# A change to a kernel

A Trainium2 kernel in Tile for eight cores. Each change is traced through the code before it is run; then its result is given, and at the end why.

## The reference

~~~python
import jax, jax.numpy as jnp
from jax import lax
import numpy as np
D_MODEL = 2048
BATCH = 1
SEQ = 512
DEPTH = 1
CHUNK = 64
D_MIX = D_MODEL
D_CONV = D_MIX // 2
CONV_GROUPS = 8
CONV_WIDTH = 3
D_GLA_V = D_MIX - D_CONV
GLA_HEADS = 4
GLA_DV = D_GLA_V // GLA_HEADS
GLA_DK = GLA_DV // 2
D_GLA_K = GLA_HEADS * GLA_DK
GATE_RANK = 16
GATE_NORMALIZER = 16.0
D_FF = 4 * D_MODEL
EPS = 1e-6
IN_SIZES = (D_CONV, D_CONV, D_CONV, D_GLA_K, D_GLA_K, D_GLA_V, D_GLA_V, GATE_RANK)
D_IN = sum(IN_SIZES)
kernel_name = "hymba_conv_gla_sqrelu_block"
def rmsnorm(x, g):
    xf = x.astype(jnp.float32)
    y = xf * lax.rsqrt(jnp.mean(xf * xf, axis=-1, keepdims=True) + EPS)
    return (y * g.astype(jnp.float32)).astype(x.dtype)
def group_rms(x, groups):
    xf = x.astype(jnp.float32).reshape(x.shape[:-1] + (groups, x.shape[-1] // groups))
    xf = xf * lax.rsqrt(jnp.mean(xf * xf, axis=-1, keepdims=True) + EPS)
    return xf.reshape(x.shape)
def short_conv_mixer(b_gate, c_gate, h, conv_w, conv_g):
    seq = h.shape[1]
    u = c_gate * h
    up = jnp.pad(u, ((0, 0), (CONV_WIDTH - 1, 0), (0, 0)))
    conv = sum(up[:, k:k + seq, :] * conv_w[:, k] for k in range(CONV_WIDTH))
    y = b_gate * conv
    return (group_rms(y, CONV_GROUPS) * conv_g.astype(jnp.float32)).astype(h.dtype)
def gla_chunk_causal(q, k, v, log_a):
    bsz, seq, nh, dk = q.shape
    dv = v.shape[-1]
    nc = seq // CHUNK
    f32 = jnp.float32
    q = q.astype(f32).reshape(bsz, nc, CHUNK, nh, dk) * (dk ** -0.5)
    k = k.astype(f32).reshape(bsz, nc, CHUNK, nh, dk)
    v = v.astype(f32).reshape(bsz, nc, CHUNK, nh, dv)
    la = log_a.astype(f32).reshape(bsz, nc, CHUNK, nh, dk)
    b_cum = jnp.cumsum(la, axis=2)
    b_end = b_cum[:, :, -1:]
    k_dec = k * jnp.exp(b_end - b_cum)
    kv = jnp.einsum('bnshk,bnshv->bnhkv', k_dec, v)
    decay = jnp.exp(b_end[:, :, 0])
    def step(state, xs):
        q_c, dec_c, kv_c = xs
        state = dec_c[..., None] * state + kv_c
        o_c = jnp.einsum('bthk,bhkv->bthv', q_c, state)
        return state, o_c
    s0 = jnp.zeros((bsz, nh, dk, dv), f32)
    xs = (jnp.moveaxis(q, 1, 0), jnp.moveaxis(decay, 1, 0), jnp.moveaxis(kv, 1, 0))
    _, o = lax.scan(step, s0, xs)
    return jnp.moveaxis(o, 0, 1).reshape(bsz, seq, nh, dv)
def setup_float32(seed: int = 0) -> dict:
    key = jax.random.key(0)
    ks = jax.random.split(key, 14)
    f32 = jnp.float32
    nrm = lambda k, shape, s: jax.random.normal(k, shape, f32) * s
    gain = lambda k, shape: 1.0 + 0.02 * jax.random.normal(k, shape, f32)
    return {
        "x": jax.random.normal(ks[0], (BATCH, SEQ, D_MODEL), f32),
        "norm1_g": gain(ks[1], (DEPTH, D_MODEL)),
        "w_in": nrm(ks[2], (DEPTH, D_MODEL, D_IN), D_MODEL ** -0.5),
        "w_gate_up": nrm(ks[3], (DEPTH, GATE_RANK, D_GLA_K), GATE_RANK ** -0.5),
        "b_gate": nrm(ks[4], (DEPTH, D_GLA_K), 0.1),
        "conv_w": nrm(ks[5], (DEPTH, D_CONV, CONV_WIDTH), CONV_WIDTH ** -0.5),
        "conv_norm_g": gain(ks[6], (DEPTH, D_CONV)),
        "gla_norm_g": gain(ks[7], (DEPTH, GLA_DV)),
        "w_out": nrm(ks[8], (DEPTH, D_MIX, D_MODEL), D_MIX ** -0.5),
        "norm2_g": gain(ks[9], (DEPTH, D_MODEL)),
        "w_ff1": nrm(ks[10], (DEPTH, D_MODEL, D_FF), D_MODEL ** -0.5),
        "w_ff2": nrm(ks[11], (DEPTH, D_FF, D_MODEL), D_FF ** -0.5),
        "norm_f_g": gain(ks[12], (D_MODEL,)),
    }
def reference_float32(x, norm1_g, w_in, w_gate_up, b_gate, conv_w, conv_norm_g, gla_norm_g,
              w_out, norm2_g, w_ff1, w_ff2, norm_f_g):
    bsz, seq, _ = x.shape
    split_at = [int(i) for i in np.cumsum(IN_SIZES)[:-1]]
    for l in range(DEPTH):
        u = rmsnorm(x, norm1_g[l])
        z = u @ w_in[l]
        cb, cc, ch, q, k, v, og, a_low = jnp.split(z, split_at, axis=-1)
        y_conv = short_conv_mixer(cb, cc, ch, conv_w[l], conv_norm_g[l])
        log_a = jax.nn.log_sigmoid(a_low @ w_gate_up[l] + b_gate[l]) / GATE_NORMALIZER
        o = gla_chunk_causal(q.reshape(bsz, seq, GLA_HEADS, GLA_DK),
                             k.reshape(bsz, seq, GLA_HEADS, GLA_DK),
                             v.reshape(bsz, seq, GLA_HEADS, GLA_DV),
                             log_a.reshape(bsz, seq, GLA_HEADS, GLA_DK))
        o = o * lax.rsqrt(jnp.mean(o * o, axis=-1, keepdims=True) + EPS)
        o = o * gla_norm_g[l].astype(jnp.float32) * jax.nn.silu(
            og.astype(jnp.float32).reshape(bsz, seq, GLA_HEADS, GLA_DV))
        y_gla = o.reshape(bsz, seq, D_GLA_V).astype(x.dtype)
        y = jnp.concatenate([y_conv, y_gla], axis=-1)
        x = x + y @ w_out[l]
        h = rmsnorm(x, norm2_g[l])
        x = x + jnp.square(jax.nn.relu(h @ w_ff1[l])) @ w_ff2[l]
    return rmsnorm(x, norm_f_g)
_drawn_inputs = setup_float32
def setup_float32(seed=0):
    import zlib
    import numpy as np
    out = dict(_drawn_inputs(seed))
    spreads = {}
    factors = {'b_gate': 3.608,
     'conv_norm_g': 4.672,
     'gla_norm_g': 7.89,
     'norm2_g': 3.511,
     'norm_f_g': 2.913}
    for name, (base, spread) in spreads.items():
        noise = np.random.default_rng([zlib.crc32(name.encode()), seed]).standard_normal(out[name].shape)
        drawn = base * np.exp(spread * noise) if base else spread * noise
        out[name] = __import__('jax').numpy.asarray(drawn.astype(out[name].dtype))
    for name, factor in factors.items():
        out[name] = (out[name] * factor).astype(out[name].dtype)
    return out
def setup_inputs():
    return {k: jnp.asarray(v).astype(jnp.bfloat16) for k, v in setup_float32(0).items()}
def reference(**inputs):
    out = reference_float32(**{k: v.astype(jnp.float32) for k, v in inputs.items()})
    return jax.tree.map(lambda v: v.astype(jnp.bfloat16), out)
~~~

## The kernel

This version passes the check below. Lines that stand in the diff are not repeated here, as marked.

~~~python
import math
from concourse import mybir
import concourse.bass as bass
C8 = ("core_a", "core_b", "hbm")
C4 = ("core_b", "hbm")
BF = mybir.dt.bfloat16
F32 = mybir.dt.float32
ACT = mybir.ActivationFunctionType
OP = mybir.AluOpType
EPS = 1e-6
def input_shard_spec():
    return {
        "w_gate_up": (None, None, C4),
        "b_gate": (None, C4),
        "conv_w": (None, C4, None),
        "conv_norm_g": (None, C4),
# ... lines 17 to 23 stand in the diff
    out = outs[0]
    groups = [list(range(8))]
    x = ins["x"][0]
    w_in = ins["w_in"][0].rearrange("(k p) n -> p k n", p=128)
    pid = nc.sync.partition_id()
    pid_v = nc.vector.partition_id()
    with tc.sbuf_pool(name="sb", bufs=1) as sb, tc.sbuf_pool(name="wk", bufs=2) as wk, tc.tile_pool(
        name="ps", bufs=1, space=bass.MemoryType.PSUM
    ) as pp:
        def bank(tag, bufs, dt=F32, n=512):
            return pp.tile([128, n], dt, name=tag, tag=tag, bufs=bufs)
# ... lines 35 to 41 stand in the diff
        w_a = sb.tile([128, 16, 32], BF, name="w_a")
        vec = sb.tile([22, 128], BF, name="vec")
# ... lines 44 to 56 stand in the diff
        hi = pid // 4
        nc.gpsimd.memset(w_a[:], 0.0)
        nc.gpsimd.memset(wg[:], 0.0)
        ldx(0)
        ldx(1)
        nc.sync.dma_start(out=vec[0:16, :], in_=ins["norm1_g"][0].rearrange("(k p) -> k p", p=128))
        nc.sync.dma_start(out=vec[16:18, :], in_=ins["norm2_g"][0].rearrange("(k p) -> k p", p=128))
        nc.sync.dma_start(out=vec[18:20, :], in_=ins["conv_norm_g"][0].rearrange("(k p) -> k p", p=128))
        nc.sync.dma_start(out=vec[20:22, :], in_=ins["gla_norm_g"][0].rearrange("(k p) -> k p", p=128))
        ldw(w_v, 4096 - hi * 3072 + (pid % 4) * 256, 256)
        ldw(w_qk[:, 1], 3584 - hi * 1408 + (pid % 4) * (hi * 128 + 128), 128)
        nc.sync.dma_start(out=w_a[:, :, 0:16], in_=w_in[:, :, 6144:6160])
        ldx(2)
        ldx(3)
        for j in range(4):
            nc.sync.dma_start(out=wg[32 * j : 32 * j + 16, :], in_=ins["w_gate_up"][0])
        nc.sync.dma_start(out=bg[:], in_=ins["b_gate"][:, :])
        nc.sync.dma_start(out=cw_b[:], in_=ins["conv_w"][0].rearrange("(m p) k -> p m k", p=128))
        ldw(w_qk[:, 0], 3072 - hi * 1024 + (pid % 4) * (hi * 128 + 128), 128)
        ldw(w_og, 5120 - hi * 5120 + (pid % 4) * 256, 256)
        wo_v = ins["w_out"][0].rearrange("(k p) n -> p k n", p=128)
        bulk = []
        def ldb(out, in_):
            d = nc.sync.dma_start(out=out, in_=in_)
            if len(bulk) >= 2:
                after(d, bulk[-2])
            bulk.append(d)
            return d
        def after(d, e):
            tc.add_manual_dep(
                d.ins,
                e.ins.name,
# ... lines 89 to 119 stand in the diff
        ones_b = sb.tile([1, 128], BF, name="ones_b")
        g = nc.gpsimd
        def fill_where_zero(t, pattern, base, cm, fill, n):
            g.affine_select(
                out=t, in_=t, pattern=pattern, base=base, channel_multiplier=cm, compare_op=OP.not_equal, fill=fill
            )
        g.memset(identz[:], 0.0)
        fill_where_zero(ident[:], [[-1, 128]], 0, 1, 1.0, 128)
        g.memset(epst[:], EPS)
        g.memset(ones_m[:], 1.0 / 128)
        g.memset(tri[:], 1.0 / 16)
        g.affine_select(
            out=tri[:], in_=tri[:], pattern=[[-1, 128]], base=0, channel_multiplier=1, compare_op=OP.is_gt, fill=0.0
        )
        g.memset(tri[64:128, 0:64], 0.0)
        g.memset(blk[:], 0.0)
        g.memset(blk[0:64, 0:1], 1.0 / 16)
        g.memset(blk[64:128, 1:2], 1.0 / 16)
# ... lines 138 to 158 stand in the diff
        nc.vector.memset(wz[:], 0.0)
        wps = bank("sm", 4)
        for _ in range(22):
            nc.tensor.matmul(wps[:, 0:256], wz[:, 0:128], wz[:], start=True, stop=True)
        wout = sb.tile([128, 1], F32, name="wout")
        nc.vector.tensor_copy(out=wout[:], in_=wps[:, 0:1])
        vps = bank("sm", 4, BF, 1024)
        nc.tensor.transpose(vps[:, 0:22], vec[:, :], ident[0:22, 0:22])
        nc.vector.tensor_copy(out=cols[:], in_=vps[:, 0:22])
        g1c = cols[:, 0:16]
        def rs(dst, src, scale, bias=0.0):
# ... lines 170 to 178 stand in the diff
            nc.vector.scalar_tensor_tensor(
                out=junk[:, 1088:],
                in0=xs[i][:, 1088:],
                scalar=1.0,
                in1=xs[i][:, 1088:],
                op0=OP.mult,
                op1=OP.mult,
                accum_out=sb_[:],
            )
            nc.vector.tensor_tensor(out=ss[:], in0=ss[:], in1=sb_[:], op=OP.add)
            r = wk.tile([128, 1], F32, name="rstd")
            rs(r[:], ss[:], 1.0 / 2048)
# ... lines 191 to 208 stand in the diff
                            dst[:, j, :], ps[:, j * 128 : j * 128 + 128], ACT.Identity, scale=g1c[:, k : k + 1]
                        )
                else:
                    nc.vector.tensor_tensor(
                        out=dst,
                        in0=ps[:].rearrange("p (j t) -> p j t", j=4),
# ... lines 215 to 232 stand in the diff
        wo2 = [w_og[:, :, 0:128], w_og[:, :, 128:256]]
        qk_s = [sb.tile([128, 2, 256], BF, name=f"qk_s{h}") for h in range(2)]
        v_s = [sb.tile([128, 2, 256], BF, name=f"v_s{h}") for h in range(2)]
        ys = [sb.tile([128, 2, 512], BF, name=f"ys{h}") for h in range(2)]
# ... lines 237 to 254 stand in the diff
                    nc.tensor.matmul(
                        aps[32 * j : 32 * j + 32, :], w_a[:, 4 * j + k, :], uT[h][:, 4 * j + k, :], start=k == 0, stop=k == 3
# ... lines 257 to 262 stand in the diff
                nc.tensor.matmul(gt, aT[:, t * 128 : t * 128 + 128], wg[:], start=True, stop=False)
                nc.tensor.matmul(gt, ones_b[:], bg[:], start=False, stop=True)
            la = t256("la")
            tmp = t256("tmp")
            nc.scalar.activation(tmp[:], G, ACT.Abs)
# ... lines 268 to 273 stand in the diff
                nc.tensor.matmul(
                    D[:, 256 + 2 * t : 258 + 2 * t], la[:, t * 128 : t * 128 + 128], blk[:], start=True, stop=True
# ... lines 276 to 296 stand in the diff
                nc.tensor.matmul(
                    kvp[c % 2][:, c // 2 * 256 : c // 2 * 256 + 256],
                    kd[r0 : r0 + 64, c // 2, :],
                    vt[r0 : r0 + 64, c // 2, :],
# ... lines 301 to 306 stand in the diff
                if n == 0:
                    nc.vector.tensor_copy(out=S[:, 0, :], in_=src)
                else:
                    nc.vector.scalar_tensor_tensor(
                        out=S[:, n, :],
                        in0=S[:, n - 1, :],
                        scalar=ex[:, 256 + c : 257 + c],
                        in1=src,
# ... lines 315 to 404 stand in the diff
                replica_groups=groups, shared_outs=[dst], sems=1, stream=f"s{next(seq)}"
            ) as cc:
                (recv,) = cc.sems
                inc = cc.remote_dma_broadcast_einops(dst, src, remote_sem=recv, repeat=pattern)
                cc.wait_inc(recv, inc, acquire=[dst])
        def alltoall(dst, src, pattern, sizes=None):
            with tc.collective(
                replica_groups=groups, shared_outs=[dst], sems=1, stream=f"s{next(seq)}"
            ) as cc:
                (recv,) = cc.sems
                inc = cc.remote_dma_broadcast_einops(dst, src, remote_sem=recv, rearrange=pattern, sizes=sizes)
                cc.wait_inc(recv, inc, acquire=[dst])
# ... lines 417 to 424 stand in the diff
        def p2(h):
            ps = bank("mm", 4)
            for m in range(2):
                pm = ps[:, m * 256 : m * 256 + 256]
                for c in range(2):
                    for r in range(8):
                        nc.tensor.matmul(
                            pm,
                            w_o[:, (r + 4) % 8 * 2 + c, m * 128 : m * 128 + 128],
                            yall[h][:, r, c, :],
                            start=c + r == 0,
                            stop=False,
                        )
                for t in range(2):
                    nc.tensor.matmul(
                        pm,
                        x_own[:, 2 * h + t, m * 128 : m * 128 + 128],
                        identz[:, 128 - 128 * t : 384 - 128 * t],
                        start=False,
                        stop=t == 1,
                    )
# ... lines 446 to 462 stand in the diff
                f = 2 * fp + j
                for k in range(16):
                    nc.tensor.matmul(
                        ps[:, j * 256 : j * 256 + 256],
                        w1[fp][:, k, j * 128 : j * 128 + 128],
                        xall[h][:, k // 2, k % 2, :],
                        start=k == 0,
                        stop=k == 15,
                    )
# ... lines 472 to 593 stand in the diff
~~~

## The check

Each version is built for the chip and then run in the instruction-level simulator with its race detector on. The run must end, and the outputs must be finite and agree with the reference within bounds. A version can fail by a data race, a semaphore race, a deadlock, NaN or inf, wrong values, a read of memory that it has not written, or a refusal by the build. The simulator fills memory that was never written with NaN and refuses most reads of bytes that still belong to an earlier tile. Tile gives a tile its slot at its first write; tiles of one tag take their slots in the order in which the code first writes them, while other ready work may be reordered; a deadlock over slots is found when the kernel is built.

## Change 1, to the kernel above

~~~diff
--- before.py
+++ after.py
@@ -17,7 +17,8 @@
         "w_out": (None, None, C8),
         "norm2_g": (None, C8),
         "w_ff1": (None, None, C8),
-        "w_ff2": (None, C8, None),
+        "w_ff2": (None, None, C8),
+        "norm_f_g": (C8,),
     }
 def kernel(tc, ins, outs):
     nc = tc.nc
@@ -35,7 +36,8 @@
         nc.scalar.preload_act_table_set("natural_log_exp_and_others")
         def share(tag, shape, name, dt=BF):
             return sb.tile(shape, dt, name=name, tag=tag)
-        xs = [share(f"x_part{i}", [128, 2048], f"x{i}") for i in range(4)]
+        xs2 = [share(f"x_{i}", [128, 2, 2048], f"x{i}") for i in range(2)]
+        xs = [xs2[i // 2][:, i % 2, :] for i in range(4)]
         w_qk = share("w2_0", [128, 2, 16, 128], "w_qk")
         w_v = share("w2_1", [128, 16, 256], "w_v")
         w_og = share("w2_2", [128, 16, 256], "w_og")
@@ -44,13 +46,13 @@
         cw_b = sb.tile([128, 2, 3], BF, name="cw_b")
         wg = sb.tile([128, 128], BF, name="wg")
         bg = sb.tile([1, 128], BF, name="bg")
-        gf_b = sb.tile([128, 512], BF, name="gf_b")
+        gf_b = sb.tile([128, 256], BF, name="gf_b")
         x_own = sb.tile([128, 4, 256], BF, name="x_own")
         w_o = sb.tile([128, 16, 256], BF, name="w_o")
-        w1 = [sb.tile([128, 16, 256], BF, name=f"w1_{i}") for i in range(4)]
+        w1 = [share(f"w1_{i}", [128, 16, 256], f"w1_{i}") for i in range(4)]
         w2 = []
         def ldx(i):
-            nc.sync.dma_start(out=xs[i][:], in_=x[i * 128 : (i + 1) * 128, :])
+            nc.sync.dma_start(out=xs[i], in_=x[i * 128 : (i + 1) * 128, :])
         def ldw(dst, off, n):
             for s in (0, 8):
                 nc.sync.dma_start(out=dst[:, s : s + 8, :], in_=w_in[:, s : s + 8, bass.ds(off, n)])
@@ -89,31 +91,30 @@
                 mybir.DependencyInfo(mybir.DependencyClass.Sync, mybir.DependencyReason.DATA),
                 reason="pace",
             )
-        for s in range(0, 16, 8):
-            ldb(w_o[:, s : s + 8, :], wo_v[:, s : s + 8, :])
-        ldb(x_own[:], x.rearrange("(a p) n -> p a n", p=128)[:, :, bass.ds(pid * 256, 256)])
+        def ldb4(dst, src):
+            for s in range(0, 16, 4):
+                ldb(dst[:, s : s + 4, :], src[:, s : s + 4, :])
+        ldb4(w_o, wo_v)
+        xo_v = x.rearrange("(a p) n -> p a n", p=128)
+        for t in (0, 2):
+            ldb(x_own[:, t : t + 2, :], xo_v[:, t : t + 2, bass.ds(pid * 256, 256)])
         w1_v = ins["w_ff1"][0].rearrange("(k p) n -> p k n", p=128)
         for i in range(4):
-            for s in range(0, 16, 8):
-                ldb(w1[i][:, s : s + 8, :], w1_v[:, s : s + 8, i * 256 : (i + 1) * 256])
-        gfv = ins["norm_f_g"].rearrange("(j c) -> j c", j=4)
-        for j in range(4):
-            nc.sync.dma_start(out=gf_b[32 * j : 32 * j + 32, :], in_=gfv[j : j + 1, :].broadcast_to([32, 512]))
-        w2_v = ins["w_ff2"][0].rearrange("(k p) n -> p k n", p=128)
+            ldb4(w1[i], w1_v[:, :, i * 256 : (i + 1) * 256])
+        nc.sync.dma_start(out=gf_b[:], in_=ins["norm_f_g"][:].unsqueeze(0).broadcast_to([128, 256]))
+        w2_v = ins["w_ff2"][0].rearrange("(r f j p) n -> f j p r n", r=8, f=4, j=2)
         def load_w2(gate):
-            for i in range(4):
-                w2.append(share(f"w2_{i}", [128, 8, 512], f"w2_{i}"))
-                for s in range(0, 8, 4):
-                    d = ldb(w2[i][:, s : s + 4, :], w2_v[:, s : s + 4, i * 512 : (i + 1) * 512])
-                    if i + s == 0:
+            for f in range(4):
+                w2.append(share(f"w2_{f}", [128, 2, 8, 256], f"w2_{f}"))
+                for j in range(2):
+                    d = ldb(w2[f][:, j], w2_v[f, j])
+                    if f + j == 0:
                         after(d, gate)
         identz = sb.tile([128, 384], BF, name="identz")
         ident = identz[:, 128:256]
         ones_m = sb.tile([128, 128], BF, name="ones_m")
         tri = sb.tile([128, 128], F32, name="tri")
         blk = sb.tile([128, 2], F32, name="blk")
-        bsum = sb.tile([128, 128], F32, name="bsum")
-        sel = [sb.tile([128, 32], BF, name=f"sel{t}") for t in range(2)]
         epst = sb.tile([128, 1], F32, name="epst")
         U = sb.tile([128, 2, 514], F32, name="U")
         lns = sb.tile([128, 1], F32, name="lns")
@@ -138,21 +139,6 @@
         g.memset(U[:, :, 0:2], 0.0)
         g.memset(lns[:], -0.5 * math.log(128.0))
         g.memset(ones_b[:], 1.0)
-        g.memset(bsum[:], 0.0)
-        for d in range(-3, 4):
-            fill_where_zero(bsum[:], [[-1, 128]], 32 * d, 1, 1.0 / 2048, 128)
-        for t in range(2):
-            g.memset(sel[t][:], 0.0)
-            for r in range(8):
-                g.affine_select(
-                    out=sel[t][:, 16 * t : 16 * t + 16],
-                    in_=sel[t][:, 16 * t : 16 * t + 16],
-                    pattern=[[-1, 16]],
-                    base=-16 * r,
-                    channel_multiplier=1,
-                    compare_op=OP.not_equal,
-                    fill=1.0,
-                )
         cols = sb.tile([128, 22], F32, name="cols")
         cw = sb.tile([128, 2, 3], F32, name="cw")
         wz = sb.tile([128, 256], BF, name="wz")
@@ -170,9 +156,9 @@
             n = src.shape[0]
             nc.scalar.activation(dst, src, ACT.Ln, bias=epst[0:n, :], scale=scale)
             nc.scalar.activation(dst, dst, ACT.Exp, scale=-0.5, bias=bias)
-        uT = [share(f"uT_prec{h}", [128, 16, 256], f"uT{h}") for h in range(2)]
+        uT = [share(f"uT_{h}", [128, 16, 256], f"uT{h}") for h in range(2)]
         def stats(i):
-            junk = wk.tile([128, 2048], BF, name="junk", bufs=1)
+            junk = wk.tile([128, 2048], BF, name="junk", tag="junk", bufs=2)
             ss = wk.tile([128, 1], F32, name="ss")
             sb_ = wk.tile([128, 1], F32, name="ssb")
             nc.scalar.activation(junk[:, 0:1088], xs[i][:, 0:1088], ACT.Square, accum_out=ss[:])
@@ -191,18 +177,17 @@
             dg = wk.tile([128, 128], BF, name="diag", bufs=4)
             nc.vector.tensor_scalar(out=dg[:], in0=ident[:], scalar1=r[:], scalar2=None, op0=OP.mult)
             return dg
-        def transp(i):
+        def transp(i, dg, tags, act):
             h, t = i // 2, i % 2
-            dg = stats(i)
             for kq in range(4):
-                ps = bank("mm", 4)
+                ps = bank(tags[kq % len(tags)], 4)
                 for j in range(4):
                     k = 4 * kq + j
                     nc.tensor.matmul(
                         ps[:, j * 128 : j * 128 + 128], xs[i][:, k * 128 : (k + 1) * 128], dg[:], start=True, stop=True
                     )
                 dst = uT[h][:, 4 * kq : 4 * kq + 4, t * 128 : t * 128 + 128]
-                if kq == 1:
+                if kq in act:
                     for j in range(4):
                         k = 4 * kq + j
                         nc.scalar.activation(
@@ -215,18 +200,17 @@
                         in1=g1c[:, 4 * kq : 4 * kq + 4].unsqueeze(2).broadcast_to([128, 4, 128]),
                         op=OP.mult,
                     )
-        def pairblock(h, ws):
-            ps = bank("mm", 4)
-            for m in range(2):
-                for k in range(16):
-                    nc.tensor.matmul(
-                        ps[:, m * 256 : m * 256 + 256], ws[m][:, k, :], uT[h][:, k, :], start=k == 0, stop=k == 15
-                    )
+        def colblock(h, w, mid=None):
+            ps = bank("mm", 4)[:, 0:256]
+            for k in range(16):
+                if k == 8 and mid:
+                    mid()
+                nc.tensor.matmul(ps, w[:, k, :], uT[h][:, k, :], start=k == 0, stop=k == 15)
             return ps
         def t256(name):
-            return wk.tile([128, 256], F32, name=name, tag="t256", bufs=5)
+            return wk.tile([128, 256], F32, name=name, tag="t256", bufs=12)
         def t512(name):
-            return wk.tile([128, 2, 256], F32, name=name, tag="t512", bufs=6)
+            return wk.tile([128, 2, 256], F32, name=name, tag="t512", bufs=2)
         def two(ap):
             return ap.rearrange("p (m t) -> p m t", m=2)
         wv2 = [w_v[:, :, 0:128], w_v[:, :, 128:256]]
@@ -237,18 +221,17 @@
         S = share("S_X1", [128, 8, 256], "S", F32)
         Sb = {}
         hi_v = pid_v // 4
-        def do_v(h):
-            ps = pairblock(h, wv2)
-            nc.scalar.copy(v_s[h][:], two(ps[:]))
-        def do_qk(h, m):
-            ps = bank("mm", 4)[:, 0:256]
-            for k in range(16):
-                nc.tensor.matmul(ps, w_qk[:, m, k, :], uT[h][:, k, :], start=k == 0, stop=k == 15)
+        def do_v(h, m, mid=None):
+            ps = colblock(h, wv2[m], mid)
+            nc.scalar.copy(v_s[h][:, m, :], ps)
+        def do_qk(h, m, mid=None):
+            ps = colblock(h, w_qk[:, m], mid)
             if m == 0:
                 nc.scalar.copy(qk_s[h][:, m, :], ps)
             else:
                 nc.vector.tensor_copy(out=qk_s[h][:, m, :], in_=ps)
-        def do_gla1(h):
+        st = [{}, {}]
+        def gla_a(h):
             aps = bank("sm", 4)[:, 0:256]
             for j in range(4):
                 for k in range(4):
@@ -257,6 +240,9 @@
                     )
             aT = wk.tile([128, 256], BF, name="aT")
             nc.vector.tensor_copy(out=aT[:], in_=aps)
+            st[h]["aT"] = aT
+        def gla_g(h):
+            aT = st[h]["aT"]
             G = bank("sm", 4)[:, 0:256]
             for t in range(2):
                 gt = G[:, t * 128 : t * 128 + 128]
@@ -268,6 +254,22 @@
             nc.scalar.activation(tmp[:], tmp[:], ACT.Exp, scale=-1.0)
             nc.scalar.activation(tmp[:], tmp[:], ACT.Ln, bias=1.0)
             nc.vector.scalar_tensor_tensor(out=la[:], in0=G, scalar=0.0, in1=tmp[:], op0=OP.min, op1=OP.subtract)
+            st[h]["la"] = la
+        def gla_t(h):
+            tp = bank("sm", 4, BF, 1024)
+            for t in range(2):
+                sl = slice(t * 128, t * 128 + 128)
+                nc.tensor.transpose(tp[:, 384 * t : 384 * t + 128], qk_s[h][:, 1, sl], ident)
+                for m in range(2):
+                    nc.tensor.transpose(
+                        tp[:, 384 * t + 128 * (m + 1) : 384 * t + 128 * (m + 2)], v_s[h][:, m, sl], ident
+                    )
+            tp3 = tp[:, 0:768].rearrange("p (t c) -> p t c", t=2)
+            vt = wk.tile([128, 2, 256], BF, name="vt")
+            nc.scalar.copy(vt[:], tp3[:, :, 128:384])
+            st[h].update(vt=vt, tp3=tp3)
+        def gla_d(h):
+            la, tp3 = st[h]["la"], st[h]["tp3"]
             D = bank("sm", 4)
             nc.tensor.matmul(D[:, 0:256], tri[:], la[:], start=True, stop=True)
             for t in range(2):
@@ -276,21 +278,13 @@
                 )
             ex = wk.tile([128, 260], F32, name="ex")
             nc.scalar.activation(ex[:], D[:, 0:260], ACT.Exp)
-            tp = bank("sm", 4, BF, 1024)
-            for t in range(2):
-                sl = slice(t * 128, t * 128 + 128)
-                nc.tensor.transpose(tp[:, 384 * t : 384 * t + 128], qk_s[h][:, 1, sl], ident)
-                for m in range(2):
-                    nc.tensor.transpose(
-                        tp[:, 384 * t + 128 * (m + 1) : 384 * t + 128 * (m + 2)], v_s[h][:, m, sl], ident
-                    )
-            tp3 = tp[:, 0:768].rearrange("p (t c) -> p t c", t=2)
-            vt = wk.tile([128, 2, 256], BF, name="vt")
-            nc.scalar.copy(vt[:], tp3[:, :, 128:384])
             kd = wk.tile([128, 2, 128], BF, name="kd")
             nc.vector.tensor_tensor(
                 out=kd[:], in0=tp3[:, :, 0:128], in1=ex[:, 0:256].rearrange("p (t c) -> p t c", t=2), op=OP.mult
             )
+            st[h].update(ex=ex, kd=kd)
+        def gla_s(h):
+            kd, vt, ex = st[h]["kd"], st[h]["vt"], st[h]["ex"]
             kvp = [bank("sm", 4), bank("sm", 4)]
             for c in range(4):
                 r0 = c % 2 * 64
@@ -301,6 +295,7 @@
                     start=True,
                     stop=True,
                 )
+            Sb = wk.tile([128, 4, 256], BF, name=f"Sb{h}", tag="Sb")
             for c in range(4):
                 n = 4 * h + c
                 src = kvp[c % 2][:, c // 2 * 256 : c // 2 * 256 + 256]
@@ -315,90 +310,95 @@
                         op0=OP.mult,
                         op1=OP.add,
                     )
-            Sb[h] = wk.tile([128, 4, 256], BF, name=f"Sb{h}", tag="Sb")
-            nc.scalar.copy(Sb[h][:], S[:, 4 * h : 4 * h + 4, :])
-        oR = {}
-        cvs = {}
-        def do_conv(h):
-            if h == 0:
+                if c % 2:
+                    nc.scalar.copy(Sb[:, c - 1 : c + 1, :], S[:, n - 1 : n + 1, :])
+            st[h]["Sb"] = Sb
+        def do_conv(h, m):
+            if h + 1 == m + 0 and m == 1:
                 nc.vector.tensor_copy(out=cw[:], in_=cw_b[:])
             o = 256 * h
-            nc.vector.tensor_tensor(out=U[:, :, 2 + o : 258 + o], in0=qk_s[h][:], in1=v_s[h][:], op=OP.mult)
-            cv = t512(f"cv{h}")
-            cvs[h] = cv
-            for m in range(2):
-                nc.vector.tensor_scalar(
-                    out=cv[:, m, :], in0=U[:, m, o + 2 : o + 258], scalar1=cw[:, m, 2:3], scalar2=None, op0=OP.mult
+            eng = nc.vector
+            eng.tensor_tensor(out=U[:, m, 2 + o : 258 + o], in0=qk_s[h][:, m, :], in1=v_s[h][:, m, :], op=OP.mult)
+            cv = t256(f"cv{h}{m}")
+            st[h][f"cv{m}"] = cv
+            eng.tensor_scalar(
+                out=cv[:], in0=U[:, m, o + 2 : o + 258], scalar1=cw[:, m, 2:3], scalar2=None, op0=OP.mult
+            )
+            for j in (1, 0):
+                eng.scalar_tensor_tensor(
+                    out=cv[:],
+                    in0=U[:, m, o + j : o + j + 256],
+                    scalar=cw[:, m, j : j + 1],
+                    in1=cv[:],
+                    op0=OP.mult,
+                    op1=OP.add,
                 )
-                for j in (1, 0):
-                    nc.vector.scalar_tensor_tensor(
-                        out=cv[:, m, :],
-                        in0=U[:, m, o + j : o + j + 256],
-                        scalar=cw[:, m, j : j + 1],
-                        in1=cv[:, m, :],
-                        op0=OP.mult,
-                        op1=OP.add,
-                    )
-        def do_gla2(h):
+        def gla_o(h):
             op = bank("sm", 4)
-            for m in range(2):
-                for c in range(4):
+            for c in range(4):
+                for m in range(2):
                     nc.tensor.matmul(
                         op[:, m * 256 + c * 64 : m * 256 + c * 64 + 64],
-                        Sb[h][:, c, m * 128 : m * 128 + 128],
+                        st[h]["Sb"][:, c, m * 128 : m * 128 + 128],
                         qk_s[h][:, 0, c * 64 : c * 64 + 64],
                         start=True,
                         stop=True,
                     )
             sq = wk.tile([128, 2, 256], BF, name="osq", tag="sq")
             nc.scalar.activation(sq[:], two(op[:]), ACT.Square)
+            st[h].update(op=op, osq=sq)
+        def gla_n(h):
+            op, sq = st[h]["op"], st[h]["osq"]
             sp = bank("sm", 4)[:, 0:256]
             for m in range(2):
                 nc.tensor.matmul(sp, ones_m[:], sq[:, m, :], start=m == 0, stop=m == 1)
             ro = t256("ro")
             rs(ro[:], sp, 0.5 / 128.0, bias=lns[:])
-            oR[h] = t512(f"oR{h}")
             for m in range(2):
+                oR = t256(f"oR{h}{m}")
                 nc.vector.scalar_tensor_tensor(
-                    out=oR[h][:, m, :],
+                    out=oR[:],
                     in0=op[:, m * 256 : m * 256 + 256],
                     scalar=cols[:, 20 + m : 21 + m],
                     in1=ro[:],
                     op0=OP.mult,
                     op1=OP.mult,
                 )
-        def do_og(h):
-            ps = pairblock(h, wo2)
-            p3 = two(ps[:])
-            cv = cvs[h]
-            m_ = t512("og_m")
-            nc.vector.tensor_scalar(out=m_[:], in0=p3, scalar1=-40.0, scalar2=None, op0=OP.max)
+                st[h][f"oR{m}"] = oR
+        def do_og(h, m, mid=None):
+            ps = colblock(h, wo2[m], mid)
+            cv = st[h][f"cv{m}"]
+            m_ = t256("og_m")
+            nc.vector.tensor_scalar(out=m_[:], in0=ps, scalar1=-80.0, scalar2=None, op0=OP.max)
+            nc.vector.tensor_tensor(out=cv[:], in0=cv[:], in1=ps, op=OP.mult)
+            sq = wk.tile([128, 256], BF, name="csq", tag="csq")
+            nc.scalar.activation(sq[:], cv[:], ACT.Square)
             nc.scalar.activation(m_[:], m_[:], ACT.Exp, scale=-1.0)
-            nc.vector.tensor_tensor(out=cv[:], in0=cv[:], in1=p3, op=OP.mult)
-            sq = wk.tile([128, 2, 256], BF, name="csq", tag="sq")
-            nc.scalar.activation(sq[:], cv[:], ACT.Square)
-            ms = bank("sm", 4)
-            nc.tensor.matmul(ms[:], ones_m[:], sq[:].rearrange("p m t -> p (m t)"), start=True, stop=True)
+            st[h][f"og{m}"] = ps, m_, sq
+        def og_ms(h, m):
+            ps, m_, sq = st[h][f"og{m}"]
+            cv, oR = st[h][f"cv{m}"], st[h][f"oR{m}"]
+            ms = bank("sm", 4)[:, 0:256]
+            nc.tensor.matmul(ms, ones_m[:], sq[:], start=True, stop=True)
+            rc = t256("rc")
+            rs(rc[:], ms, 1.0)
             nc.scalar.activation(m_[:], m_[:], ACT.Ln, bias=1.0)
             nc.scalar.activation(m_[:], m_[:], ACT.Exp, scale=-1.0)
-            rc = t512("rc")
-            rs(rc[:], two(ms[:]), 1.0)
-            nc.vector.tensor_tensor(out=oR[h][:], in0=oR[h][:], in1=p3, op=OP.mult)
+            nc.vector.tensor_tensor(out=oR[:], in0=oR[:], in1=ps, op=OP.mult)
+            nc.vector.scalar_tensor_tensor(
+                out=ys[h][:, bass.ds(1 - hi_v, 1), m * 256 : m * 256 + 256].rearrange("p o t -> p (o t)"),
+                in0=cv[:],
+                scalar=cols[:, 18 + m : 19 + m],
+                in1=rc[:],
+                op0=OP.mult,
+                op1=OP.mult,
+            )
             nc.vector.tensor_tensor(
-                out=ys[h][:, bass.ds(hi_v, 1), :].rearrange("p o (m t) -> p (o m) t", m=2),
-                in0=oR[h][:],
+                out=ys[h][:, bass.ds(hi_v, 1), m * 256 : m * 256 + 256].rearrange("p o t -> p (o t)"),
+                in0=oR[:],
                 in1=m_[:],
                 op=OP.mult,
             )
-            for m in range(2):
-                nc.vector.scalar_tensor_tensor(
-                    out=ys[h][:, bass.ds(1 - hi_v, 1), m * 256 : m * 256 + 256],
-                    in0=cv[:, m : m + 1, :],
-                    scalar=cols[:, 18 + m : 19 + m],
-                    in1=rc[:, m : m + 1, :],
-                    op0=OP.mult,
-                    op1=OP.mult,
-                )
         seq = iter(range(100))
         def allgather(dst, src, pattern):
             with tc.collective(
@@ -417,8 +417,11 @@
         yall = {}
         xall = {}
         x1g = [sb.tile([128, 2, 256], BF, name=f"x1g{h}") for h in range(2)]
-        x1r = [sb.tile([128, 8, 64], BF, name=f"x1r{h}") for h in range(2)]
-        xres = [sb.tile([128, 8, 64], BF, name=f"xres{h}") for h in range(2)]
+        x1r = [sb.tile([128, 2, 256], BF, name=f"x1r{h}") for h in range(2)]
+        ss1 = [sb.tile([128, 2], F32, name=f"ss1_{h}") for h in range(2)]
+        ss8 = [sb.tile([128, 8, 2], F32, name=f"ss8_{h}") for h in range(2)]
+        r2 = [sb.tile([128, 2], F32, name=f"r2_{h}") for h in range(2)]
+        X1 = share("S_X1", [128, 4, 256], "X1", F32)
         def e1(h):
             yall[h] = share(f"gat{h}", [128, 8, 2, 256], f"yall{h}")
             allgather(yall[h][:].rearrange("p r c f -> p r (c f)"), ys[h][:, 0, :], "R p f -> S p R f")
@@ -446,17 +449,33 @@
             for m in range(2):
                 pm = ps[:, m * 256 : m * 256 + 256]
                 nc.scalar.activation(x1g[h][:, m, :], pm, ACT.Identity, scale=cols[:, 16 + m : 17 + m])
-            for m in range(2):
-                pm = ps[:, m * 256 : m * 256 + 256]
-                nc.vector.tensor_copy(
-                    out=x1r[h][:].rearrange("p s (m t u) -> p m t s u", m=2, t=2)[:, m],
-                    in_=pm.rearrange("p (t s u) -> p t s u", t=2, s=8),
-                )
+            nc.vector.tensor_copy(out=x1r[h][:], in_=two(ps[:]))
         def e2(h):
             xall[h] = share(f"gat{2 - 2 * h}", [128, 8, 2, 256], f"xall{h}")
             allgather(xall[h][:], x1g[h][:], "R p c f -> S p R c f")
-            alltoall(xres[h][:], x1r[h][:], "R p S f -> S p R f")
+        def resid(h):
+            tp = bank("sm", 4, BF, 1024)
+            for t in range(2):
+                for m in range(2):
+                    nc.tensor.transpose(
+                        tp[:, 256 * t + 128 * m : 256 * t + 128 * m + 128], x1r[h][:, m, t * 128 : t * 128 + 128], ident
+                    )
+            X = X1[:, 2 * h : 2 * h + 2, :]
+            nc.vector.tensor_copy(out=X, in_=tp[:, 0:512].rearrange("p (t c) -> p t c", t=2))
+            for t in range(2):
+                junk = wk.tile([128, 256], BF, name="junk2", tag="csq")
+                nc.scalar.activation(junk[:], X[:, t, :], ACT.Square, accum_out=ss1[h][:, t : t + 1])
+            allgather(ss8[h][:], ss1[h][:], "R p c -> S p R c")
+            nc.vector.tensor_reduce(
+                out=r2[h][:], in_=ss8[h][:].rearrange("p r t -> p t r"), axis=mybir.AxisListType.X, op=OP.add
+            )
+            nc.vector.tensor_scalar(
+                out=r2[h][:], in0=r2[h][:], scalar1=1.0 / 2048, scalar2=EPS, op0=OP.mult, op1=OP.add
+            )
+            nc.vector.reciprocal(out=r2[h][:], in_=r2[h][:])
         aT2 = [sb.tile([128, 8, 256], BF, name=f"aT2_{h}") for h in range(2)]
+        aall = [[], []]
+        atags = [["uT_0", "uT_1", "x_0", "x_1"], ["w1_0", "w1_1", "w1_2", "w1_3"]]
         def p3(h, fp):
             ps = bank("mm", 4)
             for j in range(2):
@@ -472,122 +491,104 @@
             rl = t512("rl")
             nc.scalar.activation(rl[:], two(ps[:]), ACT.Relu)
             e = nc.vector.tensor_tensor(out=aT2[h][:, 2 * fp : 2 * fp + 2, :], in0=rl[:], in1=rl[:], op=OP.mult)
+            al = share(atags[h][fp], [128, 8, 2, 256], f"aall{h}{fp}")
+            aall[h].append(al)
+            allgather(al[:], aT2[h][:, 2 * fp : 2 * fp + 2, :], "R p c f -> S p R c f")
             return e
-        prec = {}
+        ftags = ["gat1", "gat2", "gat0", "gat1"]
         def p4(i):
             h, t = i // 2, i % 2
-            part = share(f"x_part{i}", [128, 2048], f"part{i}")
-            if t == 0:
-                prec[h] = share(f"uT_prec{h}", [128, 2, 2048], f"prec{h}")
-            for j in range(4):
-                ps = bank("mm", 4)
-                for f in range(8):
-                    nc.tensor.matmul(
-                        ps[:], aT2[h][:, f, t * 128 : t * 128 + 128], w2[j][:, f, :], start=f == 0, stop=f == 7
-                    )
-                dst = part[:, j * 512 : j * 512 + 512]
-                if j % 2 == 0:
-                    nc.vector.tensor_copy(out=dst, in_=ps[:])
-                else:
-                    nc.scalar.copy(dst, ps[:])
-            alltoall(prec[h][:, t, :], part[:], "R (S t) c -> S (R t) c", sizes={"t": 16, "S": 8})
-        X1b = share("S_X1", [128, 2, 512], "X1", F32)
-        X1 = [X1b[:, h, :] for h in range(2)]
-        r2 = [sb.tile([128, 1], F32, name=f"r2_{h}") for h in range(2)]
-        fin = [sb.tile([128, 512], BF, name=f"fin{h}") for h in range(2)]
-        def rowsum(dst_ps, src):
-            junk = wk.tile([128, 512], BF, name="junk2", tag="sq")
-            s = wk.tile([128, 1], F32, name="s1")
-            nc.scalar.activation(junk[:], src, ACT.Square, accum_out=s[:])
-            nc.tensor.matmul(dst_ps, bsum[:], s[:], start=True, stop=True)
-        def resid(h):
-            ps = bank("sm", 4)
-            for r in range(8):
-                for m in range(2):
-                    cb = 2 * r + m
-                    j = cb // 4
-                    nc.tensor.matmul(
-                        ps[32 * j : 32 * j + 32, cb % 4 * 128 : cb % 4 * 128 + 128],
-                        xres[h][:, r, 32 * m : 32 * m + 32],
-                        ident[:],
-                        start=True,
-                        stop=True,
-                    )
-            nc.vector.tensor_copy(out=X1[h], in_=ps[:])
-            q = bank("sm", 4)[:, 0:1]
-            rowsum(q, X1[h])
-            nc.vector.tensor_scalar(out=r2[h][:], in0=q, scalar1=EPS, scalar2=None, op0=OP.add)
-            nc.vector.reciprocal(out=r2[h][:], in_=r2[h][:])
-        def final(h):
-            F = bank("sm", 4)
-            for j in range(4):
-                for t in range(2):
-                    nc.tensor.matmul(
-                        F[32 * j : 32 * j + 32, :],
-                        sel[t][:],
-                        prec[h][:, t, j * 512 : j * 512 + 512],
-                        start=t == 0,
-                        stop=t == 1,
-                    )
-            x2 = wk.tile([128, 512], F32, name="x2", tag="t512", bufs=6)
+            ps = bank("mm", 4)[:, 0:256]
+            for fp in range(4):
+                for j in range(2):
+                    for r in range(8):
+                        nc.tensor.matmul(
+                            ps,
+                            aall[h][fp][:, r, j, t * 128 : t * 128 + 128],
+                            w2[fp][:, j, r, :],
+                            start=fp + j + r == 0,
+                            stop=fp == 3 and j == 1 and r == 7,
+                        )
+            x2 = t256("x2")
             nc.vector.scalar_tensor_tensor(
-                out=x2[:], in0=F[:], scalar=r2[h][:], in1=X1[h], op0=OP.mult, op1=OP.add
-            )
-            q = bank("sm", 4)[:, 0:1]
-            rowsum(q, x2[:])
+                out=x2[:], in0=ps, scalar=r2[h][:, t : t + 1], in1=X1[:, i, :], op0=OP.mult, op1=OP.add
+            )
+            ss = wk.tile([128, 1], F32, name="ss2")
+            fin = wk.tile([128, 258], BF, name="fin", bufs=2)
+            junk = wk.tile([128, 256], BF, name="junk2", tag="csq")
+            nc.scalar.activation(junk[:], x2[:], ACT.Square, accum_out=ss[:])
+            nc.vector.tensor_tensor(out=fin[:, 0:256], in0=x2[:], in1=gf_b[:], op=OP.mult)
+            nc.vector.tensor_copy(out=fin[:, 256:257], in_=ss[:])
+            nc.vector.tensor_tensor(out=fin[:, 257:258], in0=ss[:], in1=fin[:, 256:257], op=OP.subtract)
+            fall = share(ftags[i], [128, 8, 258], f"fall{i}")
+            allgather(fall[:], fin[:], "R p c -> S p R c")
+            tot = wk.tile([128, 1], F32, name="tot")
+            nc.vector.tensor_reduce(
+                out=tot[:], in_=fall[:, :, 256:258], axis=mybir.AxisListType.XY, op=OP.add
+            )
             rf = wk.tile([128, 1], F32, name="rf")
-            rs(rf[:], q, 1.0)
-            nc.vector.scalar_tensor_tensor(
-                out=fin[h][:], in0=x2[:], scalar=rf[:], in1=gf_b[:], op0=OP.mult, op1=OP.mult
-            )
-            fall = share(f"gat{2 - h}", [128, 8, 512], f"fall{h}")
-            allgather(fall[:], fin[h][:], "R p c -> S p R c")
-            for j in range(4):
-                for t in range(2):
-                    p0 = 32 * j + 16 * t
-                    eng = nc.sync if t == 0 else nc.scalar
-                    eng.dma_start(
-                        out=out[0, h * 256 + t * 128 : h * 256 + t * 128 + 128, j * 512 : j * 512 + 512].rearrange(
-                            "(r u) c -> u r c", r=8
-                        ),
-                        in_=fall[p0 : p0 + 16, :, :],
-                    )
-        transp(0)
-        transp(1)
-        do_v(0)
-        do_qk(0, 1)
-        do_gla1(0)
-        do_qk(0, 0)
-        do_conv(0)
-        do_gla2(0)
-        do_og(0)
-        e1(0)
-        transp(2)
-        transp(3)
-        do_v(1)
-        do_qk(1, 1)
-        do_gla1(1)
-        do_qk(1, 0)
-        do_conv(1)
-        do_gla2(1)
-        p2(0)
-        e2(0)
-        do_og(1)
-        e1(1)
-        gate = p3(0, 0)
-        p3(0, 1)
-        p2(1)
-        e2(1)
-        load_w2(gate)
-        p3(0, 2)
-        p3(0, 3)
-        resid(0)
-        for f in range(4):
-            p3(1, f)
-        resid(1)
-        p4(0)
-        p4(1)
-        final(0)
-        p4(2)
-        p4(3)
-        final(1)
+            rs(rf[:], tot[:], 1.0 / 2048)
+            fo = wk.tile([128, 8, 256], BF, name="fo", tag="junk", bufs=2)
+            nc.vector.tensor_scalar(
+                out=fo[:, 0:4, :], in0=fall[:, 0:4, 0:256], scalar1=rf[:], scalar2=None, op0=OP.mult
+            )
+            nc.vector.tensor_scalar(
+                out=fo[:, 4:5, :], in0=fall[:, 4:5, 0:256], scalar1=rf[:], scalar2=None, op0=OP.mult
+            )
+            nc.scalar.activation(fo[:, 5:8, :], fall[:, 5:8, 0:256], ACT.Identity, scale=rf[:])
+            for c in range(2):
+                nc.sync.dma_start(
+                    out=out[0, i * 128 : i * 128 + 128, c * 1024 : c * 1024 + 1024],
+                    in_=fo[:, 4 * c : 4 * c + 4, :].rearrange("p r c -> p (r c)"),
+                )
+        with tc.manual_schedule(engines={mybir.EngineType.PE}):
+            d0 = stats(0)
+            transp(0, d0, ["mm"], (1,))
+            d1 = stats(1)
+            transp(1, d1, ["sm"], (1, 3))
+            do_v(0, 0)
+            do_v(0, 1)
+            do_qk(0, 1)
+            gla_a(0)
+            d2 = stats(2)
+            transp(2, d2, ["mm"], (1,))
+            gla_g(0)
+            gla_t(0)
+            do_conv(0, 1)
+            d3 = stats(3)
+            transp(3, d3, ["mm"], (1,))
+            do_qk(0, 0, lambda: gla_d(0))
+            do_og(0, 1, lambda: gla_s(0))
+            do_conv(0, 0)
+            do_og(0, 0, lambda: gla_o(0))
+            do_v(1, 0, lambda: (gla_n(0), og_ms(0, 1)))
+            do_v(1, 1, lambda: og_ms(0, 0))
+            e1(0)
+            do_qk(1, 1)
+            gla_a(1)
+            do_conv(1, 1)
+            do_qk(1, 0, lambda: gla_g(1))
+            do_conv(1, 0)
+            gla_t(1)
+            p2(0)
+            e2(0)
+            gla_d(1)
+            do_og(1, 0, lambda: gla_s(1))
+            do_og(1, 1, lambda: gla_o(1))
+            gla_n(1)
+            og_ms(1, 0)
+            og_ms(1, 1)
+            e1(1)
+            resid(0)
+            p3(0, 0)
+            gate = p3(0, 1)
+            load_w2(gate)
+            p2(1)
+            e2(1)
+            p3(0, 2)
+            resid(1)
+            p3(0, 3)
+            for f in range(4):
+                p3(1, f)
+            for i in range(4):
+                p4(i)
~~~

### Trace

1. Hunks in diff order.
 - Specs: `w_ff2` is now sharded on columns, and `norm_f_g` is sharded C8.
 - Tiles: `xs` become views of two 8 KiB tiles `x_0`, `x_1`. `gf_b` shrinks and the `w1_i` slots can now be shared.
 - Loads: `ldb4` loads in four pieces, and `w2` has a new layout `[128, 2, 8, 256]`. `bsum` and `sel` go.
 - `stats`/`transp`: `junk` gets two slots; `transp` takes its diag, bank tags and ACT set.
 - `pairblock` becomes `colblock` with a `mid` callback. `t256` goes from 5 to 12 slots and `t512` from 6 to 2.
 - GLA, conv and og are split into pieces that hand over through `st`; the og clamp becomes -80.
 - Residual: `x1r` keeps its layout, `xres` goes, and `ss1`/`ss8`/`r2` and `X1` [128,4,256] come.
 - FFN: `p3` all-gathers activations into `uT_*`, `x_*`, `w1_*`. `p4` contracts all of D_FF and gathers `fin`.
 - PE runs under `manual_schedule` in code order.

2. `w2` indices. Local `w_ff2` is [8192, 256], and `"(r f j p) n"` with r=8, f=4, j=2 gives p=128. Row = 1024r + 256f + 128j + p. In `p3`, core r computes local columns fp*256 + j*128 + p of its 1024 `w_ff1` columns, so the global row is the same. First trip: r=0, fp=0, j=0 gives row p. Middle: r=3, fp=2, j=1 gives 3072+512+128+p. Last: 7168+768+128+p ends at 8191. `aall[h][fp][:, r, j, ...]` against `w2[fp][:, j, r, :]` agrees. Start is true only at sum 0 and stop only at (3,1,7): 64 matmuls, one group per bank.

3. Residual. `p2` yields [column, token]. `x1r` holds [128, m, 256 tokens], and `resid` transposes four 128-blocks to `tp[:, 256 * t + 128 * m ...]`, so X1 is [token, 256 own columns]. Transpose output is BF in a BF bank, as PE transposes require. The sum of squares goes to `ss1[:, t]`, is gathered to [128,8,2], reduced over r, scaled by 1/2048, given EPS and inverted. Since relu squared scales as r squared, multiplying by 1/(mean+eps) in `p4` is right, per token through `r2[h][:, t : t + 1]`.

4. Final norm. `fin` has x2*g in 0:256, the bf16 sum in 256 and its remainder in 257. The reduce over `fall[:, :, 256:258]` adds both for eight cores into F32, so the sum is good to about 16 bits. `gf_b` has the core's own 256 gains, matching its columns. The r-major output order matches columns 256r. fo parts 0:4, 4:5 and 5:8 cover all eight, and both output DMAs read written bytes. The extra bf16 rounding is one step.

5. Is anything in `st` read before it is made? `gla_d(0)` in the middle of `do_qk(0,0)` needs la and tp3, made by `gla_g` and `gla_t` earlier. `gla_s(0)` needs kd and vt: made. `gla_o(0)` needs `Sb` and `qk_s[0][:, 0]`: `do_qk(0,0)` is complete by then. `og_ms(0,1)` needs oR1, made by `gla_n(0)` just before it in the tuple. `do_og(0,1)` needs cv1, from `do_conv(0,1)`. `do_conv(0,1)` needs v m=1 and k m=1, both written. For h=1, `do_conv(1,m)` precedes `do_og(1,m)`. The cast of `cw` runs when h=0, m=1, which is the first conv call. U for h=1 reads from offset 256; columns 256 and 257 come from h=0 (2 to 257). These close.

6. PSUM slots under fixed PE order. "sm" first-half order from `gla_a(0)` on: aps, G, tp, D, kvp0, kvp1, op, sp, ms, ms. When D is taken, tp is live: two. kvp needs kd, which releases tp. op is live with sp: two. ms follows. In the second half tp stays from `gla_t(1)` to `gla_d(1)` across `p2(0)`, which uses "mm" only. `resid` takes one. Never above four.
 "mm": og(0,1) and og(0,0) stay open while `do_v(1,0)` holds a third; `og_ms(0,1)` inside it frees one. `do_v(1,1)` takes a fourth at most. og(1,0) and og(1,1) close in their `og_ms`. No cycle.

7. SBUF slots. `t256`: cv01, og_m, cv00, og_m, ro, oR0, oR1, rc is eight live of twelve, even with a trailing la and tmp ten. `csq`: both og halves hold two slots and no third is asked for before `og_ms`. The next users are `junk2` in `resid(0)`, after `og_ms(1,1)`. `sq`, `Sb`, `aT`, `ex` have one per half with two slots. `t512` serves only `rl`. `junk`/`fo` are 4 KiB each, two slots.

8. Does a shared slot lose live data? `uT_0` is last read by `do_og(0,0)`, `uT_1` by `do_og(1,1)`, and x_0/x_1 by `transp`; all precede `p3(0,*)`. `w1_fp` is last read by the matmuls of `p3(1,fp)`, and `aall[1][fp]` comes after them. On another core the slot may still be in use when data is sent; `shared_outs=[dst]` names the destination to the collective, the same primitive that covered `gat0` from yall0 to xall1.
 gat1: yall1, fall0, fall3. gat2: xall0, fall1. gat0: yall0, xall1, fall2. Each earlier user's reads precede in code. X1 over S: `gla_s(1)` precedes `resid(0)`. w2 over w_qk, w_v, w_og: the loads follow `do_og(1,1)`.

9. Can the paced SP queue wait on itself? `load_w2` waits for the result of `p3(0,1)`, which needs xall0 and w1, all issued earlier; it needs no w2 byte. Later collectives only wait behind loads that can finish.

10. Matmul groups cut by `mid`: `colblock`'s group sits in an "mm" bank and the mids write "sm" banks. The zero region is one bank (the Trainium skill, PSUM), so the open group keeps its bits. `gla_o` with c outermost issues single start/stop matmuls on disjoint columns; clearing bits leaves data. The `kvp` row tiles 0 and 64 still go to different banks.

11. Operand rules. `kd`, `oR * ps`, `cv * ps` and the `p4` add each have one PSUM input. PSUM writes outside PE do not appear. `fin` mixes BF and F32 in SBUF, which is legal. The reduce outputs are F32. The ys write merges `"p o t -> p (o t)"` with o of size 1: strides 512 and 1 with t=256 would not merge for o>1, but with one element it is a plain run. The clamp -80 gives exp(80) near 5.5e34, finite in fp32, and og never gets there.

12. Space. Growth in KiB: junk +4, t256 +7, csq +1, fin about +1. Shrinkage: t512 -8, xres -2, old fin -2, gf_b -0.5, bsum -0.5. Net is about zero.

13. Streams and semaphores: 12 collectives become 2+2+2+8+4 = 18, each with `sems=1`. 256 semaphores exist per core (the Trainium skill, overview). The ready signalling inside the collective is not printed; this remains a small risk.

14. Weighing. No fault was found. The riskiest new access is the remote write of `aall[1][fp]` into the `w1_fp` slot; it closes with the allocation after that `p3`'s matmuls and `shared_outs=[dst]`. Small risks left are builder limits on collectives and the size-1 merge. The forecast is a pass.

Verdict before the run: it passes the check (chance of passing: 84 in 100).

### Result

The version passed the check.

## Why change 1 passed

A near version produced NaN or inf:

~~~text
concourse.bass_interp.WorkerFailure: Worker process crashed during simulation: 4 (exit code 1), 7 (exit code 1), 8 (exit code 1)
Worker 4 raised bass_rust.NonfiniteError: fin_1509 has 1 nan elements, 0.0030281007751937986%
(The other workers' errors are in this exception's `raised`, and on stderr.)
~~~

From that version to this one:

~~~diff
--- before.py
+++ after.py
@@ -514,13 +514,16 @@
                 out=x2[:], in0=ps, scalar=r2[h][:, t : t + 1], in1=X1[:, i, :], op0=OP.mult, op1=OP.add
             )
+            ss = wk.tile([128, 1], F32, name="ss2")
             fin = wk.tile([128, 258], BF, name="fin", bufs=2)
             junk = wk.tile([128, 256], BF, name="junk2", tag="csq")
-            nc.scalar.activation(junk[:], x2[:], ACT.Square, accum_out=fin[:, 256:258].bitcast(F32))
+            nc.scalar.activation(junk[:], x2[:], ACT.Square, accum_out=ss[:])
             nc.vector.tensor_tensor(out=fin[:, 0:256], in0=x2[:], in1=gf_b[:], op=OP.mult)
+            nc.vector.tensor_copy(out=fin[:, 256:257], in_=ss[:])
+            nc.vector.tensor_tensor(out=fin[:, 257:258], in0=ss[:], in1=fin[:, 256:257], op=OP.subtract)
             fall = share(ftags[i], [128, 8, 258], f"fall{i}")
             allgather(fall[:], fin[:], "R p c -> S p R c")
             tot = wk.tile([128, 1], F32, name="tot")
             nc.vector.tensor_reduce(
-                out=tot[:], in_=fall[:, :, 256:258].bitcast(F32), axis=mybir.AxisListType.XY, op=OP.add
+                out=tot[:], in_=fall[:, :, 256:258], axis=mybir.AxisListType.XY, op=OP.add
             )
             rf = wk.tile([128, 1], F32, name="rf")
~~~

The near version let ScalarE write its F32 sum of squares straight into two bf16 columns, `accum_out=fin[:, 256:258].bitcast(F32)`, and then sent `fin` through the all-gather as bf16. The low half of an fp32 word is arbitrary mantissa bits. Read as bf16, those bits can have an all-ones exponent, which is a NaN or an infinity. The message fits: `fin_1509 has 1 nan elements`, and 0.0030281% is one element of 128 × 258 = 33,024. The message does not name its column, but the diff leaves the line that writes columns 0:256 as it was and that version passed, so the element lies in columns 256:258.

The message shows that the simulator checked `fin` for non-finite values as bf16, the dtype in which the all-gather reads and sends it. The bits would have been a sound fp32 value once bitcast back, so harm on a chip is not shown (not run).

The passing version keeps every stored element a real bf16 number. The sum goes to the F32 tile `ss`; `nc.vector.tensor_copy(out=fin[:, 256:257], in_=ss[:])` stores its rounded value, and `op=OP.subtract` stores the remainder in column 257. `axis=mybir.AxisListType.XY` then adds 8 × 2 values per partition into the F32 `tot`, which needs no bitcast.

The trace in hindsight. The forecast was right. Step 4 decided it: it read column 256 as the sum, 257 as its remainder, and the reduce as adding both over eight cores. It did not say that the split also keeps the bf16 tile finite, which is the risk the near version met; step 14 named the `w1_fp` slot instead.

Step 1 is false in one place: it says that `x1r` keeps its layout, but the diff changes it from `[128, 8, 64]` to `[128, 2, 256]`, the layout that step 3 then uses.

Step 7 undercounts in one place: "`sq`, `Sb`, `aT`, `ex` have one per half with two slots" holds, but the `t256` list, "cv01, og_m, cv00, og_m, ro, oR0, oR1, rc is eight live", omits the second rc and cv11, the next tiles of that tag in code order. With la and tmp these make twelve in all, so they fit twelve slots.

Step 13's ready signalling is inside the collective and is not printed; the pass settles that doubt and the size-1 merge, for the simulator.

To carry over. When fp32 data rides inside a bf16 tile through a bitcast and the tile is then read or sent as bf16, check whether its halves read as finite bf16, because this simulator checks the data in the dtype in which it is read; a rounded value plus its remainder avoids the question.
